# A change to a kernel

A Trainium2 kernel in raw Bass. Each change is traced through the code before it is run; then its result is given, and at the end why.

## The inputs

From the reference program:

~~~python
D_MODEL = 1024
BATCH = 1
SEQ = 512
DEPTH = 1
CTX_LEN = 256
GRID_W = 64
EPS = 1e-6
MIX_WIDTH = D_MODEL
GLA_WIDTH = MIX_WIDTH // 2
DIFF_WIDTH = MIX_WIDTH - GLA_WIDTH
GLA_HEADS = 4
GLA_DV = GLA_WIDTH // GLA_HEADS
GLA_DK = GLA_DV // 2
GLA_QK = GLA_HEADS * GLA_DK
GLA_GATE_RANK = 16
GLA_GATE_NORM = 16.0
GLA_CHUNK = 64
DIFF_HEADS = 4
DIFF_DV = DIFF_WIDTH // DIFF_HEADS
DIFF_DH = DIFF_DV // 2
ROPE_BASE = 10000.0
ROPE_AXIS_DIM = DIFF_DH // 2
Q_BLOCK = 128
FFN_HIDDEN = ((8 * D_MODEL // 3 + 255) // 256) * 256
IN_SIZES = (GLA_QK, GLA_QK, GLA_WIDTH, GLA_WIDTH, 2 * GLA_GATE_RANK, DIFF_WIDTH, DIFF_WIDTH, DIFF_WIDTH)
W_IN_COLS = sum(IN_SIZES)
POOL_WINDOWS = (2, 4, 8, 16)
N_POOL_GROUPS = len(POOL_WINDOWS)
POOL_GROUP_DIM = D_MODEL // 8
POOL_W = N_POOL_GROUPS * POOL_GROUP_DIM
FOX_HEADS = 8
FOX_HEAD_DIM = 64
FOX_W = FOX_HEADS * FOX_HEAD_DIM
OFF_POOL = 0
OFF_Q = OFF_POOL + POOL_W
OFF_K = OFF_Q + FOX_W
OFF_V = OFF_K + FOX_W
OFF_F = OFF_V + FOX_W
def setup_inputs(seed=0):
    out = dict(first_inputs(seed))
    for name, value in second_inputs(seed + 1).items():
        if name != "x":
            out[name + "_2"] = value
    return out
def setup_inputs(seed=0):
    import zlib
    import numpy as np
    out = dict(_drawn_inputs(seed))
    spreads = {}
    factors = {'b_mod': 3.4,
     'norm1_g': 7.922,
     'gla_gate_bias': 7.413,
     'gla_norm_g': 8.0,
     'diff_q_norm_g': 8.0,
     'diff_k_norm_g': 8.0,
     'diff_lambda_q': 7.992,
     'diff_lambda_k': 7.442,
     'diff_norm_g': 64.0,
     'norm2_g': 7.656,
     'conv_b_2': 64.0,
     'mix_pre_g_2': 8.0,
     'mix_post_g_2': 8.0,
     'b_forget_2': 4.08,
     'pool_scale_2': 8.0,
     'w_fox_br_2': 2.722,
     'xa_pre_g_2': 8.0,
     'xa_post_g_2': 26.093,
     'mem_g_2': 8.0,
     'ffn_pre_g_2': 8.0,
     'ffn_post_g_2': 28.455}
    for name, (base, spread) in spreads.items():
        noise = np.random.default_rng([zlib.crc32(name.encode()), seed]).standard_normal(out[name].shape)
        drawn = base * np.exp(spread * noise) if base else spread * noise
        out[name] = __import__('jax').numpy.asarray(drawn.astype(out[name].dtype))
    for name, factor in factors.items():
        out[name] = (out[name] * factor).astype(out[name].dtype)
    return out
~~~

## The kernel

This version passes the check below. Parts that the changes do not touch are left out, as marked.

~~~python
import itertools
import math
from collections import namedtuple
from contextlib import ExitStack
import numpy as np
import concourse.bass as bass
from concourse import mybir
F32 = mybir.dt.float32
F32R = mybir.dt.float32r
U8 = mybir.dt.uint8
ALU = mybir.AluOpType
ACT = mybir.ActivationFunctionType
AX = mybir.AxisListType
D = 1024
S = 512
# ... lines 16 to 35 left out
def weight_plan():
    plan = []
    def add(key, w, c0, cn, k0, nk, raw=False):
        plan.append((key, w, c0, cn, k0, nk, raw))
    def mt(key, w, c0, nk, cn=128):
# ... lines 41 to 57 left out
    for half in range(2):
# ... lines 59 to 91 left out
    for half in range(2):
# ... lines 93 to 109 left out
    def wait_ge(self, sem, value):
        if value > self.met.get(id(sem), 0):
            self.met[id(sem)] = value
            self.e.wait_ge(sem, value)
Sems = namedtuple("Sems", [
# ... lines 115 to 129 left out
    "fh", "yh", "sqh", "xo0",
    "uh", "ul", "rt", "rtv", "rq",
    "qmh", "qml",
# ... lines 133 to 138 stand in the diff
    def __getitem__(self, name):
        return self.value[name]
JOBS = (["x", "ctx"] + [f"dk{i}{p}" for i in range(4) for p in "xc"] + ["h0", "h1", "dq0", "dq1", "dq2", "h2",
        "h3", "dq3", "d0", "d1", "d2", "d3", "norm2", "mixpre", "mem", "mixpost", "xapre", "xapost0", "xapost1", "ffnpre", "ffnpost0",
        "ffnpost1"])
def build(nc, ap, out):
    ctx = ExitStack()
    plan = weight_plan()
    J = {p[0]: j for j, p in enumerate(plan)}
    NU = len(plan) - 16
    job = Order(JOBS)
    with ctx:
        def sem(name):
            return ctx.enter_context(nc.semaphore(name))
        def place(name, shape, dt, at):
            with ExitStack() as own:
                own.enter_context(nc.sbuf_tensor(name + "_at", [128, at // 4], F32))
                return own.enter_context(nc.sbuf_tensor(name, [128] + list(shape), dt))
# ... lines 157 to 175 left out
        modv = fix("modv", [48, 2])
        gsv = fix("gsv", [4, 8])
        small = fix("small", [64])
        sd = fix("statd", [32])
        tots = fix("tots", [48])
        W_AT = o
        W = fix("W", [512])
        R_AT = o
        R = [fix(f"R{i}", [512]) for i in range(2)]
        tmp = [fix(f"tmp{i}", [512]) for i in range(4)]
        XT0 = o
        xT = fix("xT", [8, 512])
        raw = [fix(f"raw{i}", [1024]) for i in range(4)]
        whi = [fix(f"whi{i}", [1024], F32R) for i in range(3)]
        wlo = [fix(f"wlo{i}", [1024], F32R) for i in range(3)]
        W0 = o
        WN = 212800 - 4 - W0
        pall = ctx.enter_context(nc.psum_tensor("pall", [128, 4096], F32))
        def work(name, shape, dt, kb):
            assert kb * KB + int(np.prod(shape)) * 4 <= WN, (name, kb, WN / KB)
            return place(name, shape, dt, W0 + int(kb * KB))
        def over_x(name, shape, kb):
            return place(name, shape, F32, XT0 + kb * KB)
        def bank(b, n=512, c=0):
            return pall[:, 512 * b + c:512 * b + c + n]
# ... lines 201 to 203 left out
        def f(a):
            return a.bitcast(F32)
# ... lines 206 to 242 left out
        S_ = work("S_", [2, 2, 4, 128], F32, 106)
# ... lines 244 to 254 left out
        Kl = [work(f"Kl{i}", [768], F32R, a + 3) for i, a in enumerate((94, 72))]
        Qh = [work(f"Qh{i}", [512], F32R, a + 6) for i, a in enumerate((94, 72))]
        Ql = [work(f"Ql{i}", [512], F32R, a + 8) for i, a in enumerate((94, 72))]
        mixh = work("mixh", [8, 512], F32R, 0)
        mixl = work("mixl", [8, 512], F32R, 16)
        EB = [(work(f"e0{i}", [768], F32, a), work(f"e1{i}", [768], F32, a + 3)) for i, a in enumerate((106, 112, 82))]
        PT = [work(f"PT{i}", [6, 128], F32, a) for i, a in enumerate((88, 91, 118))]
        acc = work("acc", [512], F32, 124)
# ... lines 263 to 268 stand in the diff
        h3l = work("h3l", [8, 512], F32R, 16)
        g3h = work("g3h", [8, 512], F32R, 32)
# ... lines 271 to 317 left out
        s_raw = [sem(f"s_raw{i}") for i in range(4)]
        s_m = [sem(f"s_m{i}") for i in range(13)]
# ... lines 320 to 322 left out
                  (pinv[:, :, :], "pinv")]
        CONST = 16 * len(consts)
# ... lines 325 to 336 stand in the diff
        gd_raw = raw[J_GD % 4][:, 0:256].rearrange("p (k c) -> p k c", c=32)
        NORMS = ([("A", 2 * k + c) for k, c in FIRST] + [("n2", i) for i in range(8)] + [("mixpre", i) for i in range(8)]
                 + [("mem", i) for i in range(8)])
        nt_at = Order(NORMS)
        by_pool = {("mixpre", i) for i in range(1, 8, 2)}
        ml_at = Order([n for n in NORMS if n not in by_pool])
        mlg_at = Order([n for n in NORMS if n in by_pool])
        def norm_done(name, i):
            return (s.mlg, mlg_at[name, i]) if (name, i) in by_pool else (s.ml, ml_at[name, i])
        turned = bank(6, 8).rearrange("p (t y c) -> p y t c", t=2, c=2)
# ... lines 347 to 363 stand in the diff
        at = {n: i % 8 for i, n in enumerate(fills)}
        parts = [("pb", 0, 0)]
# ... lines 366 to 368 left out
        for i, n in enumerate(p[:2] for p in parts if p[2] == 0):
# ... lines 370 to 372 left out
        fills = [("fb", m) for m in range(8)] + ["mem"] + [("mo", m) for m in range(8)] + ["mixpost", "xapre"] + [("mk", m) for m in range(4)]
# ... lines 374 to 379 left out
        fills = [("xo", m) for m in range(8)] + [("xoh", 6), ("xoh", 7), ("xapost", 0), ("xapost", 1), "ffnpre"]
        for half in range(2):
# ... lines 382 to 387 left out
        def ffn_bank(w, g, part, jj):
            return bank(at[w, 2 * part + jj]) if jj < 2 else bank(at[g[part], jj])
# ... lines 390 to 414 left out
        half_of = (slice(0, 256), slice(256, 512))
# ... lines 416 to 419 left out
        @block.sync
        def _(e):
# ... lines 422 to 428 stand in the diff
            for i in range(4):
                e.dma_start(xT[:, 2 * i:2 * i + 2, :], ap["x"][:, 2 * i:2 * i + 2, :]).then_inc(s_m[8 + i], 16)
            for n in range(16):
                j = NU + n
                src = ap["weights"][offs[j]:offs[j + 1]].rearrange("(p k c) -> p k c", p=128, c=256)
                e.dma_start(mod1[n][:, :, :], src).then_inc(s_m[n // 2], 16)
                if n == 7:
                    e.dma_start(cmT[:, 0:4, :], ap["ctx"][:, 0:4, :]).then_inc(s_m[12], 16)
# ... lines 437 to 444 left out
            for j in range(4, NU):
                load(j)
                for i in range(*DOT_LOADS.get(j, (0, 0))):
                    if i < 4:
                        w.wait_ge(s.mt, nt_at["A", 14])
# ... lines 450 to 454 left out
                    e.dma_start(dot_rows(i)[:, :], ap["wmod"][16 + i]).then_inc(s_m[4 + i % 4], 16)
            w.wait_ge(s.xo0, 2)
            e.dma_start(out[:, 0:2, half_of[0]], xT[:, 0:2, half_of[0]]).then_inc(s.out, 16)
            for k in range(0, 8, 2):
                w.wait_ge(s.xo, k + 2)
                e.dma_start(out[:, k:k + 2, half_of[1]], xT[:, k:k + 2, half_of[1]]).then_inc(s.out, 16)
            w.wait_ge(s.out, 16 * 8)
        @block.scalar
        def _(e):
            w = Waits(e)
            a = itertools.count(1).__next__
            table = ["silu"]
            made = [0]
            def use_exp():
                if table[0] != "exp":
                    e.preload_act_table_set("natural_log_exp_and_others")
# ... lines 471 to 488 stand in the diff
                use_exp()
                w.wait_ge(s.p_sum, k)
                if name in ("d0", "d1", "d2", "d3"):
                    e.activation(r, m, ACT.Ln, scale=1.0 / dim).then_inc(s.act, 1)
                else:
                    e.activation(r, m, ACT.Ln, bias=eps, scale=1.0 / dim).then_inc(s.act, 1)
                w.wait_ge(s.act, a())
                e.activation(r, r, ACT.Exp, scale=-0.5).then_inc(s.act, 1)
            def root_end(name, n, dim):
# ... lines 498 to 500 left out
                e.activation(W[:, 0:n], R[k % 2][:, 0:n], ACT.Square, scale=math.sqrt(0.5 / dim)).then_inc(s.root, 1)
# ... lines 502 to 517 left out
            def first_squares(ks):
                for k in ks:
                    w.wait_ge(s_m[8 + k // 2], 16)
                    e.activation(xsq[k][:, :], xT[:, k, :], ACT.Square).then_inc(s.sq, 1)
            def ctx_squares(ks):
                for k in ks:
                    w.wait_ge(*((s_m[12], 16) if k < 4 else (s.cm, 16)))
                    e.activation(csq[:, k, :], cmT[:, k, :], ACT.Square).then_inc(s.sq, 1)
            def first_hi(units):
                for k, c in units:
# ... lines 528 to 530 left out
                    e.activation((hch if c else hxh)[:, k, :], tmp[(at_ - 1) % 4][:, 0:n], ACT.Identity,
                                 bias=modv[:, k, c:c + 1]).then_inc(s.mh, 1)
# ... lines 533 to 720 left out
            def gate_silu():
                w.wait_ge(s.gq, 2 + 4)
                e.activation(rS[:, :, :], rS[:, :, :], ACT.Silu).then_inc(s.rsilu, 1)
                table[0] = "silu"
                use_exp()
# ... lines 726 to 833 left out
            e.activation(cbx2[:, :], cbx2[:, :], ACT.Silu).then_inc(s.cb, 1)
            table[0] = "silu"
            use_exp()
            for m in range(8):
                hi(J[("wo", m, 0)] + 2)
                w.wait_ge(s.xw, m + 1)
                if m == 1:
                    w.wait_ge(s.dfl, 4)
# ... lines 842 to 875 stand in the diff
                    hi(J[("f1d", half, m, 8)] + 2)
                    if half:
                        w.wait_ge(s.xw, 8 + 8 * half + m + 1)
                        if m == 1:
                            w.wait_ge(s.flo, 22)
                        square_of(1, m, xT[:, m, :])
                        e.activation(g3h[:, m, :], xT[:, m, :], ACT.Copy, scale=v("mix_pre_g_2", m)).then_inc(s.uh, 1)
            hi(J[("zv", 0)] + 2)
            root("mixpre", bank(at["mixpre"]), 512, D)
            for k in range(8):
                w.wait_ge(s.mt, nt_at["mixpre", k])
                e.activation(h3h[:, k, :], tmp[k % 4][:, :], ACT.Copy).then_inc(s.mh, 1)
# ... lines 888 to 900 left out
            e.activation(tmp[0][:, :], bank(at["zf"]), ACT.Identity, bias=bfr[:, 8:9]).then_inc(s.zfb, 1)
# ... lines 902 to 907 left out
            e.activation(tmp[1][:, :], tmp[1][:, :], ACT.Ln, bias=1.0).then_inc(s.zfl, 1)
# ... lines 909 to 1131 left out
            for half in range(2):
# ... lines 1133 to 1148 left out
                for m in range(8 if half == 0 else 6):
# ... lines 1150 to 1153 left out
                    else:
                        w.wait_ge(s.yn, 24 + m + 1)
                        if m == 1:
                            w.wait_ge(s.flo, 22 + 22)
# ... lines 1158 to 1170 left out
            for k in range(8):
                w.wait_ge(s.xs, k + 1)
                e.activation(xT[:, k, half_of[1]], bank(last_banks[k], 256), ACT.Copy).then_inc(s.xo, 1)
            for k in range(2, 8, 2):
                w.wait_ge(s.xo0, k + 2)
                e.dma_start(out[:, k:k + 2, half_of[0]], xT[:, k:k + 2, half_of[0]]).then_inc(s.out, 16)
        @block.vector
        def _(e):
            w = Waits(e)
            d = itertools.count(1).__next__
# ... lines 1181 to 1198 stand in the diff
                w.wait_ge(s.root, k)
                add = 0.0 if name in ("d0", "d1", "d2", "d3") else EPS * dim
                e.scalar_tensor_tensor(W[:, 0:n], m, add, W[:, 0:n], ALU.add, ALU.mult).then_inc(s.rsum, 1)
                w.wait_ge(s.rsum, k)
                e.scalar_tensor_tensor(r, W[:, 0:n], 1.5, r, ALU.subtract, ALU.mult, reverse0=True).then_inc(s.rstd, 1)
# ... lines 1204 to 1217 left out
            def first_mods(q):
                k = 2 * q
                w.wait_ge(s.mdt, q + 1)
                bias = v("b_mod", 0, 16).rearrange("p (y t) -> p y t", y=2)[:, :, k:k + 2].unsqueeze(3).to_broadcast([128, 2, 2, 2])
                to = modv[:, 0:16, :].rearrange("p (y t) c -> p y t c", y=2)[:, :, k:k + 2, :]
                e.tensor_tensor(to, turned, bias, ALU.add).then_inc(s.mdv, 1)
# ... lines 1224 to 1228 left out
            def first_norm(k, c):
                n = 256 if c else 512
                at_ = nt_at["A", 2 * k + c]
                w.wait_ge(s.ml, at_ - 4)
                e.scalar_tensor_tensor(tmp[(at_ - 1) % 4][:, 0:n], (cmT if c else xT)[:, k, :], gsv[:, c, k:k + 1],
                                       inv("ctx" if c else "x", n), ALU.mult, ALU.mult).then_inc(s.mt, 1)
# ... lines 1235 to 1288 left out
            def dots2(key):
                for i in range(*DOTS2[key]):
                    w.wait_ge(s_m[4 + i % 4], 16 * (i // 4 + 3))
                    w.wait_ge(s.cb, 2 if i < 16 else 3)
                    r = dot_rows(i)[:, :]
                    e.tensor_tensor_reduce(r, r, (cbx if i < 16 else cbx2)[:, :], 1.0, 0.0, ALU.mult, ALU.add,
                                           accum_out=modv[:, 16 + i, 0:1]).then_inc(s.md, 1)
            def gate(i):
                hp, z = i // 2, i % 2
                g1, g2 = G1[i % 2], G2[i % 2]
                F_ = Fc[:, z, hp, :]
# ... lines 1300 to 1303 left out
                last = win(F_)[:, :, 127]
# ... lines 1305 to 1318 left out
            def level_gaps(i):
# ... lines 1320 to 1324 left out
                F_, E_ = pr(Fc[:, 0, hp, 0:512]), pr(Fc[:, 1, hp, 0:512])
# ... lines 1326 to 1342 left out
            def mod_bias(m, n):
                w.wait_ge(s.md, m + n - 16)
                e.tensor_tensor(modv[:, m:m + n, 0], modv[:, m:m + n, 0], v("b_mod", m, n), ALU.add).then_inc(s.mod2, 1)
# ... lines 1346 to 1371 left out
            def state(i):
# ... lines 1373 to 1378 left out
                for k in range(1, 5):
                    to = own if k == 1 else S_[:, z, hp, order[k + 1], :]
# ... lines 1381 to 1578 left out
            w.wait_ge(s.mod2, 1)
            for m in range(8):
# ... lines 1581 to 1585 left out
                dots2(("wo", m, 0))
            lo(J[("f1w", 0)] + 2)
            mod_bias(24, 16)
            w.wait_ge(s.mod2, 2)
            e.scalar_tensor_tensor(gsv[:, 2, :], modv[:, 32:40, 0], 1.0, v("norm2_g", 0, 8), ALU.add,
                                   ALU.mult).then_inc(s.mod2, 1)
# ... lines 1592 to 1604 stand in the diff
                if k:
                    second_rest(k - 1)
            second_rest(7)
            def gain_rest(u0, h_, l_, gain, k):
# ... lines 1609 to 1636 stand in the diff
                                           ALU.add).then_inc(s.xw, 1)
                    if half:
# ... lines 1639 to 1641 left out
            def pre_norm(name, gain, h_, l_, units=()):
                for k in range(9):
                    if k < 8:
# ... lines 1645 to 1647 left out
                        e.scalar_tensor_tensor(tmp[k % 4][:, :], xT[:, k, :], v(gain, k), r, ALU.mult, ALU.mult).then_inc(s.mt, 1)
                    if k and (name, k - 1) not in by_pool:
                        w.wait_ge(s.mh, nt_at[name, k - 1])
                        e.tensor_tensor(l_[:, k - 1, :], tmp[(k - 1) % 4][:, :], f(h_[:, k - 1, :]), ALU.subtract).then_inc(s.ml, 1)
# ... lines 1652 to 1727 left out
            for t in range(18):
                todo = parts_of(t)
                both = (2 * t, 2 * t + 1)
# ... lines 1731 to 1987 left out
        def _(e):
# ... lines 1989 to 2079 left out
            head_low(1)
            head_low(2)
            def norm_rest(name, h_, l_):
# ... lines 2083 to 2088 stand in the diff
                    p = Pb[i % 4][:, 0:128 * (qt + 1)]
                    c = 4 * (i % 4)
                    w.wait_ge(s.drec, 32 + i + 1)
# ... lines 2092 to 2101 left out
        def _(e):
            w = Waits(e)
            freed = {b: [] for b in range(8)}
            def fill(b):
                for sem_, value in freed[b]:
                    w.wait_ge(sem_, value)
# ... lines 2108 to 2114 stand in the diff
                    j = J[key]
                    a, b = unit(j)
                    for kk in range(plan[j][5]):
                        ready(k)
                        for o_, xh, xl in outs:
                            e.matmul(o_, a[:, kk, :], xh(k), start=(k == 0), stop=False)
                            e.matmul(o_, a[:, kk, :], xl(k), start=False, stop=False)
                            mm = e.matmul(o_, b[:, kk, :], xh(k), start=False, stop=(k == nk - 1))
                        k += 1
                        if kk == plan[j][5] - 1:
                            mm.then_inc(s.used, 1)
                        if between and k in between:
                            between[k]()
# ... lines 2128 to 2141 left out
            def tokens(name, k, banks, xh, xl, ready, between=None):
                j = J[(name, k)]
                a, b = unit(j)
                for kk in range(2):
                    for i, o_ in enumerate(banks):
# ... lines 2147 to 2149 left out
                        h_, l_ = xh(k + kk, i), xl(k + kk, i)
# ... lines 2151 to 2290 left out
            def turn_keys(i):
# ... lines 2292 to 2295 left out
                for k, win_ in enumerate(windows[z][:5]):
                    to = bank(6, 128, 128 * k) if k < 4 else bank(7, 128)
# ... lines 2298 to 2301 left out
            def state(i):
# ... lines 2303 to 2307 left out
                for k, win_ in enumerate(windows[z][:5]):
                    to = bank(6, 128, 128 * k) if k < 4 else bank(7, 128)
# ... lines 2310 to 2315 left out
            def item(j):
# ... lines 2317 to 2335 left out
                if k == 0:
                    w.wait_ge(s.lmul, 7 * hp + MG)
                    for lev in range(1, MG + 1):
                        t = level_at(7 * hp + lev - 1)[2]
                        b = 64 >> (lev - 1)
                        for c in range(0, 512, 2 * b):
                            for kc_, qc in ((c, c + b), (c + b, c)):
                                for sub in range(2):
                                    p = slice(64 * sub, 64 * sub + 64)
                                    to = bank(6 + sub)[kc_ % 128:kc_ % 128 + b, qc:qc + b]
# ... lines 2346 to 2553 left out
            for m in range(3, 8):
                b = wo_bank[m]
                fill(b)
                gemm([("wo", m, 0)], [(bank(b), lambda k: mixh[:, k, :], lambda k: mixl[:, k, :])], mix_ready)
                freed[b] = [(s.xw, m + 1)]
            square_sums(0, "norm2", 7)
# ... lines 2560 to 2565 stand in the diff
                    fill(at["f1w", 0])
                    keep_clock(22, bank(at["f1w", 0]), a[:, 0, 0:128], a[:, 0, :])
# ... lines 2568 to 2579 stand in the diff
                    b = at["f1d", half, m]
                    fill(b)
                    gemm([("f1d", half, m, 0), ("f1d", half, m, 8)],
                         [(bank(b), lambda k: fh[:, k, :], lambda k: fl[:, k, :])], hidden_ready, nk=11)
# ... lines 2584 to 2607 left out
            w.wait_ge(*lo_done(J_ZF))
# ... lines 2609 to 2644 left out
            def part(g, m, k0):
                b = at[g, m]
                a, c = unit(J[(g, m, 0)])
                xh, xl, nk = (pmh, pml, 4) if g == "pb" else (h3h, h3l, 8)
# ... lines 2649 to 2889 left out
            def half_wide(n):
# ... lines 2891 to 2894 left out
                for i in range(4):
                    o_ = at["f2w", i]
# ... lines 2897 to 2902 left out
                o_ = at["ffnpre"]
# ... lines 2904 to 2928 left out
            def half_part(m, k0, sub):
# ... lines 2930 to 2932 left out
                to = half_bank[m, sub]
# ... lines 2934 to 3033 left out
    for _, w, c0, cn, k0, nk, _ in weight_plan():
# ... lines 3035 to 3060 left out
~~~

## The check

Each version is built for the chip and then run in the instruction-level simulator with its race detector on. The run must end, and the outputs must be finite and agree with the reference within bounds. A version can fail by a data race, a semaphore race, a deadlock, NaN or inf, wrong values, a read of memory that it has not written, or a refusal by the build. The simulator fills memory that was never written with NaN and refuses most reads of bytes that still belong to an earlier tile.

## Change 1, to the kernel above

~~~diff
--- before.py
+++ after.py
@@ -133,6 +133,7 @@
     "sil", "fmul", "fhi", "flo", "ca", "cv",
     "idb", "cth", "vf", "vm", "zfb", "zfl", "plt", "plh", "pll", "pm", "sg", "mr", "gadd", "meh", "mel",
 ])
+Seven = namedtuple("Seven", ["sum", "hi", "lo", "done", "copy", "add", "tsum", "thi", "tlo"])
 class Order:
     def __init__(self, names):
         self.value = {n: i + 1 for i, n in enumerate(names)}
@@ -263,6 +264,12 @@
         DG = work("DG", [512], F32, 104)
         h2h = work("h2h", [8, 512], F32R, 32)
         h2l = work("h2l", [8, 512], F32R, 48)
+        n2 = work("n2", [8, 512], F32, 92)
+        t_sum = [work(f"t_sum{i}", [4, 256], F32, 70 + 4 * i) for i in range(4)]
+        t_hi = [work(f"t_hi{i}", [4, 256], F32R, a) for i, a in enumerate((24, 16, 114))] + [h2h[:, 0:4, 256:512]]
+        t_lo = [work(f"t_lo{i}", [4, 256], F32R, a) for i, a in enumerate((28, 20, 118))] + [h2l[:, 0:4, 256:512]]
+        t_bias = tots[:, 0:4]
+        w_sum = [work(f"w_sum{i}", [512], F32, a) for i, a in enumerate((108, 122))]
         fh = work("fh", [11, 512], F32R, 64)
         fl = work("fl", [11, 512], F32R, 86)
         h3h = work("h3h", [8, 512], F32R, 0)
@@ -325,12 +332,56 @@
         offs = [0]
         for (_, _, _, cn, _, nk, _) in plan:
             offs.append(offs[-1] + 128 * cn * nk)
+        seven = Seven(s_m[0], s_m[1], s_m[2], s_m[3], s_m[8], s_m[9], s_m[10], s_m[11], s_m[12])
+        begun = Seven(32, 32, 32, 32, 16, 16, 16, 16, 16)
+        PAIRS = range(20)
+        RUN = (J[("f1g", 2, 0)], J[("f1g", 11, 0)])
+        RUN_END = (J[("f1d", 0, 0, 0)], J[("f1d", 1, 0, 0)])
+        RUN_P = (0, 63, 140)
+        paired = {J[(g, q + 2, 0)] for q in PAIRS for g in ("f1g", "f1u")}
+        nth = [j + 1 - sum(1 for i in paired if i < j) for j in range(len(plan))]
+        def slot(j):
+            if j < RUN[0]:
+                return j % 3
+            if j < RUN[1]:
+                return (j - RUN_END[0] + RUN[0] + 2) % 3
+            return (j - RUN_END[1] + slot(RUN[1] - 3)) % 3
+        def part_slot(p):
+            r = int(p >= RUN_P[1])
+            return (p - RUN_P[r] + 2 * slot(RUN[r] - 3)) % 6
+        def factor(p):
+            h = part_slot(p)
+            c = slice(512 * (h % 2), 512 * (h % 2) + 512)
+            return whi[h // 2][:, c], wlo[h // 2][:, c]
+        def part_free(p):
+            r = int(p >= RUN_P[1])
+            n = p - RUN_P[r]
+            return (s.used, nth[RUN[r] - 3 + n // 2]) if n < 6 else (seven.done, begun.done + p - 5)
+        def slot_free(j):
+            for r in range(2):
+                if RUN_END[r] <= j < RUN_END[r] + 3:
+                    return seven.done, begun.done + 1 + max(p for p in range(RUN_P[r], RUN_P[r + 1]) if part_slot(p) // 2 == slot(j))
+            return s.used, nth[j - 3] if j >= 3 else 0
+        def raw_free(j):
+            if j in paired:
+                q = (j - RUN[0]) // 2 if j < RUN[1] else 9 + (j - RUN[1]) // 2
+                u = (j - RUN[j >= RUN[1]]) % 2
+                return seven.lo, begun.lo + 7 * q + 6 + u
+            return lo_done(j)
+        def pair_raw(q):
+            return [raw[J[(g, q + 2, 0)] % 4] for g in ("f1g", "f1u")]
+        def pair_landed(q):
+            return [(s_raw[j % 4], 16 * (j // 4 + 1)) for j in (J[("f1g", q + 2, 0)], J[("f1u", q + 2, 0)])]
+        def part_source(q, i):
+            g, u_ = pair_raw(q)
+            return (g[:, 0:512], g[:, 512:1024], w_sum[q % 2][:, :], g[:, 0:512], u_[:, 0:512], g[:, 512:1024],
+                    u_[:, 512:1024])[i]
         def lo_done(j):
-            return s.lo_v, j + 1
+            return s.lo_v, nth[j]
         def cols(j):
             return plan[j][3] * plan[j][5]
         J_ZF = J[("zf",)]
-        zf_h, zf_l = [t[J_ZF % 3].rearrange("p (k g c) -> p k g c", k=8, c=8) for t in (whi, wlo)]
+        zf_h, zf_l = [t[slot(J_ZF)].rearrange("p (k g c) -> p k g c", k=8, c=8) for t in (whi, wlo)]
         zf_raw = raw[J_ZF % 4][:, 0:64].rearrange("p (k c) -> p k c", c=8).unsqueeze(2).to_broadcast([128, 8, 16, 8])
         J_GD = J[("gd", 0)]
         gd_w = whi[J_GD % 3].rearrange("p (k g c) -> p k g c", k=8, c=32)
@@ -347,17 +398,18 @@
         xsq = [tmp[0], tmp[1], tmp[2], tmp[3], acc, W, R[0], R[1]]
         DOTS2 = {("gqk", 6): (0, 4), ("gd", 0): (4, 8), ("gv", 0): (8, 12), ("gv", 2): (12, 16)}
         DOTS2 |= {("wo", m, 0): (16 + m, 17 + m) for m in range(8)}
-        DOTS2 |= {("f1u", 3 + m, 0): (24 + m, 25 + m) for m in range(8)}
+        DOTS2 |= {("f1d", 0, m, 0): (24 + m, 25 + m) for m in range(8)}
         DOT_LOADS = {6: (0, 4), 7: (4, 8), 8: (8, 12), 9: (12, 16), J["wo", 6, 0]: (16, 20), J["wo", 7, 0]: (20, 21)}
-        DOT_LOADS |= {J["f1w", 2 * k]: (21 + k, 22 + k) for k in range(3)} | {J["f1g", 2 + m, 0]: (24 + m, 25 + m) for m in range(8)}
+        DOT_LOADS |= {J["f1w", 2 * k]: (21 + k, 22 + k) for k in range(3)} | {J["f1g", 2 + m, 0]: (24 + m, 25 + m) for m in range(4)}
+        DOT_LOADS |= {J["f1d", 0, 3 + m, 0]: (28 + m, 29 + m) for m in range(4)}
         def dot_rows(i):
             return (mraw if i < 16 else mraw2 if i < 24 else mraw3)[i % 4]
         fills = []
         for half in range(2):
             fills += [("f1w", i) for i in range(4)] if half == 0 else []
             for j in range(11 * half + (0 if half else 2), 11 * half + 11):
-                fills += [("f1g", j), ("f1u", j)]
-            fills += [("f1d", half, m) for m in range(8)]
+                fills += [("f1g", j), ("f1u", j), ("f1b", j)]
+            fills += [("f1d", half, m) for m in range(-4 * half, 8)]
         fills += ["mixpre"] + [("zv", i) for i in range(4)] + ["zf", ("zq", 0), ("zk", 0), "ci"]
         fills += [(n, i) for i in range(1, 4) for n in ("zq", "zk")] + [("zu", i) for i in range(4)]
         fills += [("gp", 0)] + [("pw", i) for i in range(4)]
@@ -422,7 +474,7 @@
             w = Waits(e)
             def load(j):
                 if j >= 4:
-                    w.wait_ge(*lo_done(j - 4))
+                    w.wait_ge(*raw_free(j - 4))
                 src = ap["weights"][offs[j]:offs[j + 1]].rearrange("(p n) -> p n", p=128)
                 e.dma_start(raw[j % 4][:, 0:cols(j)], src).then_inc(s_raw[j % 4], 16)
             e.dma_start(ident[:, :], ap["ident"]).then_inc(s.cc, 16)
@@ -471,18 +523,20 @@
                     table[0] = "exp"
             def hi(upto):
                 for j in range(made[0], min(upto + 1, NU)):
+                    if j in paired:
+                        break
                     w.wait_ge(s_raw[j % 4], 16 * (j // 4 + 1))
-                    w.wait_ge(s.used, j - 2)
+                    w.wait_ge(*slot_free(j))
                     if j == J_GD:
                         e.activation(gd_w[:, :, 0:3, :], gd_raw.unsqueeze(2).to_broadcast([128, 8, 3, 32]),
                                      ACT.Copy).then_inc(s.hi, 1)
                     elif j == J_ZF:
                         e.activation(zf_h, zf_raw, ACT.Copy).then_inc(s.hi, 1)
                     else:
-                        e.activation(whi[j % 3][:, 0:cols(j)], raw[j % 4][:, 0:cols(j)], ACT.Copy).then_inc(s.hi, 1)
+                        e.activation(whi[slot(j)][:, 0:cols(j)], raw[j % 4][:, 0:cols(j)], ACT.Copy).then_inc(s.hi, 1)
                     made[0] = j + 1
             def used(key):
-                w.wait_ge(s.used, J[key] + 1)
+                w.wait_ge(s.used, nth[J[key]])
             def root_start(name, m, n, dim):
                 k = job[name]
                 r = R[k % 2][:, 0:n]
@@ -842,34 +896,97 @@
                 square_of(0, m, xT[:, m, :])
             hi(J[("f1w", 0)] + 2)
             root("norm2", bank(7), 512, D)
-            def split_norm(name, h_, bias=None):
-                for k in range(8):
-                    w.wait_ge(s.mt, nt_at[name, k])
-                    if bias is None:
-                        e.activation(h_[:, k, :], tmp[k % 4][:, :], ACT.Copy).then_inc(s.mh, 1)
-                    else:
-                        e.activation(h_[:, k, :], tmp[k % 4][:, :], ACT.Identity, bias=bias(k)).then_inc(s.mh, 1)
-            split_norm("n2", h2h, lambda k: modv[:, 24 + k, 0:1])
+            for k in range(8):
+                w.wait_ge(s.mt, nt_at["n2", k])
+                e.activation(h2h[:, k, :], n2[:, k, :], ACT.Identity, bias=modv[:, 24 + k, 0:1]).then_inc(s.mh, 1)
+            def part_hi(q, i):
+                p = 7 * q + i
+                w.wait_ge(*part_free(p))
+                if i in (0, 1, 6):
+                    w.wait_ge(*pair_landed(q)[i // 6])
+                else:
+                    w.wait_ge(seven.sum, begun.sum + 4 * q + (2, 3, 1, 4)[i - 2])
+                e.activation(factor(p)[0], part_source(q, i), ACT.Copy).then_inc(seven.hi, 1)
+            def pair_copy(q, i):
+                chain, both = bank(at["f1u", q + 2], 256), bank(at["f1b", q + 2], 256)
+                w.wait_ge(seven.done, begun.done + 7 * q + (1, 3, 4, 5)[i])
+                if q:
+                    w.wait_ge(seven.add, begun.add + 3 * q - 3 + (1, 3, 2, 2)[i])
+                to = (W[:, 0:256], W[:, 256:512], R[0][:, 0:256], R[0][:, 256:512])[i]
+                e.activation(to, both if i == 2 else chain, ACT.Copy).then_inc(seven.copy, 1)
+            def t_high(i):
+                w.wait_ge(seven.tsum, begun.tsum + i + 1)
+                if i == 0 or i == 3:
+                    if i:
+                        used(("f1w", 6))
+                    e.activation(t_hi[i][:, :, :], t_sum[i][:, :, :], ACT.Copy).then_inc(seven.thi, 1)
+                    return
+                if i == 2:
+                    w.wait_ge(s.mod2, 4)
+                for k in range(4):
+                    e.activation(t_hi[i][:, k, :], t_sum[i][:, k, :], ACT.Identity,
+                                 bias=modv[:, 28 + k, 0:1] if i == 1 else t_bias[:, k:k + 1]).then_inc(seven.thi, 1)
+            def gate_silu(jj):
+                if jj >= 2:
+                    w.wait_ge(seven.add, begun.add + 3 * (jj - 2) + 3)
+                    e.activation(tmp[jj % 2][:, :], tmp[jj % 2][:, :], ACT.Silu).then_inc(s.sil, 1)
+                else:
+                    used(("f1w", 6))
+                    e.activation(tmp[jj % 2][:, :], bank(at["f1w", jj]), ACT.Silu).then_inc(s.sil, 1)
+            def hidden_hi(jj):
+                w.wait_ge(s.fmul, jj + 1)
+                if jj == 3:
+                    w.wait_ge(seven.tlo, begun.tlo + 10)
+                if jj == 11:
+                    used(("f1d", 0, 7, 8))
+                e.activation(fh[:, jj % 11, :], tmp[2 + jj % 2][:, :], ACT.Copy).then_inc(s.fhi, 1)
             for half in range(2):
-                for jj in range(11 * half, 11 * half + 11):
-                    j = jj - 11 * half
-                    if jj == 0:
-                        hi(J[("f1w", 6)] + 2)
-                        used(("f1w", 6))
-                    if jj >= 2:
-                        hi(J[("f1g", jj, 0)] + 2)
-                        used(("f1g", jj, 0))
-                    w.wait_ge(s.fmul, jj - 1)
-                    if jj == 0:
-                        w.wait_ge(s.ml, ml_at["n2", 7])
-                    e.activation(tmp[jj % 2][:, :], ffn_bank("f1w", ("f1g", "f1u"), 0, jj), ACT.Silu).then_inc(s.sil, 1)
-                    table[0] = "silu"
-                    if jj >= 2:
-                        hi(J[("f1u", jj, 0)] + 2)
-                    w.wait_ge(s.fmul, jj + 1)
-                    if jj == 11:
-                        used(("f1d", 0, 7, 8))
-                    e.activation(fh[:, j, :], tmp[2 + jj % 2][:, :], ACT.Copy).then_inc(s.fhi, 1)
+                first, last = ((0, 8), (9, 19))[half]
+                if half == 0:
+                    hi(J[("f1w", 6)])
+                    e.preload_act_table_set("silu_and_others")
+                    t_high(0)
+                table[0] = "silu"
+                for q in range(first, last + 1):
+                    part_hi(q, 0)
+                    if q >= first + 2:
+                        hidden_hi(q)
+                    if q > first:
+                        pair_copy(q - 1, 1)
+                    if q == 1:
+                        hidden_hi(0)
+                    part_hi(q, 1)
+                    if q == 0:
+                        t_high(1)
+                        t_high(2)
+                    if q > first:
+                        pair_copy(q - 1, 2)
+                    if q == 1:
+                        hidden_hi(1)
+                    part_hi(q, 2)
+                    if q > first:
+                        pair_copy(q - 1, 3)
+                    part_hi(q, 3)
+                    part_hi(q, 4)
+                    part_hi(q, 5)
+                    if q > first:
+                        gate_silu(q - 1 + 2)
+                    pair_copy(q, 0)
+                    part_hi(q, 6)
+                    if q == 0:
+                        t_high(3)
+                        gate_silu(0)
+                        gate_silu(1)
+                made[0] = RUN_END[half]
+                hidden_hi(last + 1)
+                pair_copy(last, 1)
+                pair_copy(last, 2)
+                hi(RUN_END[half])
+                pair_copy(last, 3)
+                hi(RUN_END[half] + 1)
+                gate_silu(last + 2)
+                hi(RUN_END[half] + 2)
+                hidden_hi(last + 2)
                 if half:
                     use_exp()
                 for m in range(8):
@@ -1181,18 +1298,20 @@
             made = [0]
             def lo(upto):
                 for j in range(made[0], min(upto + 1, NU)):
-                    w.wait_ge(s.hi, j + 1)
+                    if j in paired:
+                        break
+                    w.wait_ge(s.hi, nth[j])
                     n = cols(j)
                     if j == J_GD:
                         e.tensor_tensor(gd_w[:, :, 3, :], gd_raw, f(gd_w[:, :, 0, :]), ALU.subtract).then_inc(s.lo_v, 1)
                     elif j == J_ZF:
                         e.tensor_tensor(zf_l, zf_raw, f(zf_h), ALU.subtract).then_inc(s.lo_v, 1)
                     else:
-                        e.tensor_tensor(wlo[j % 3][:, 0:n], raw[j % 4][:, 0:n], f(whi[j % 3][:, 0:n]),
+                        e.tensor_tensor(wlo[slot(j)][:, 0:n], raw[j % 4][:, 0:n], f(whi[slot(j)][:, 0:n]),
                                         ALU.subtract).then_inc(s.lo_v, 1)
                     made[0] = j + 1
             def used(key):
-                w.wait_ge(s.used, J[key] + 1)
+                w.wait_ge(s.used, nth[J[key]])
             def newton(name, m, n, dim):
                 k = job[name]
                 r = R[k % 2][:, 0:n]
@@ -1592,13 +1711,12 @@
             newton("norm2", bank(7), 512, D)
             def second_norm(k):
                 r = inv("norm2")
-                w.wait_ge(s.ml, ml_at["n2", k] - 4 if k >= 4 else 0)
                 w.wait_ge(s.xw, k + 1)
                 w.wait_ge(s.mod2, 3)
-                e.scalar_tensor_tensor(tmp[k % 4][:, :], xT[:, k, :], gsv[:, 2, k:k + 1], r, ALU.mult, ALU.mult).then_inc(s.mt, 1)
+                e.scalar_tensor_tensor(n2[:, k, :], xT[:, k, :], gsv[:, 2, k:k + 1], r, ALU.mult, ALU.mult).then_inc(s.mt, 1)
             def second_rest(k):
                 w.wait_ge(s.mh, nt_at["n2", k])
-                e.scalar_tensor_tensor(h2l[:, k, :], tmp[k % 4][:, :], modv[:, 24 + k, 0:1], f(h2h[:, k, :]), ALU.add,
+                e.scalar_tensor_tensor(h2l[:, k, :], n2[:, k, :], modv[:, 24 + k, 0:1], f(h2h[:, k, :]), ALU.add,
                                        ALU.subtract).then_inc(s.ml, 1)
             for k in range(8):
                 second_norm(k)
@@ -1609,28 +1727,123 @@
                 w.wait_ge(s.uh, u0 + k + 1)
                 e.scalar_tensor_tensor(l_[:, k, :], xT[:, k, :], v(gain, k), f(h_[:, k, :]), ALU.mult,
                                        ALU.subtract).then_inc(s.ul, 1)
+            def pair_sum(q, i):
+                g, u_ = pair_raw(q)
+                s2 = w_sum[q % 2][:, :]
+                if i == 0:
+                    for landed in pair_landed(q):
+                        w.wait_ge(*landed)
+                    m = e.tensor_tensor(u_[:, 0:512], g[:, 0:512], u_[:, 0:512], ALU.subtract)
+                elif i == 1:
+                    w.wait_ge(seven.sum, begun.sum + 4 * q + 1)
+                    if q >= 2:
+                        w.wait_ge(seven.lo, begun.lo + 7 * (q - 2) + 3)
+                    m = e.tensor_tensor(s2, u_[:, 512:1024], u_[:, 0:512], ALU.subtract)
+                elif i == 2:
+                    w.wait_ge(seven.sum, begun.sum + 4 * q + 2)
+                    w.wait_ge(seven.lo, begun.lo + 7 * q + 1)
+                    m = e.tensor_tensor(g[:, 0:512], s2, g[:, 0:512], ALU.add)
+                else:
+                    w.wait_ge(seven.sum, begun.sum + 4 * q + 2)
+                    w.wait_ge(seven.lo, begun.lo + 7 * q + 2)
+                    m = e.tensor_tensor(g[:, 512:1024], g[:, 512:1024], s2, ALU.subtract)
+                m.then_inc(seven.sum, 1)
+            def part_lo(q, i):
+                p = 7 * q + i
+                w.wait_ge(seven.hi, begun.hi + p + 1)
+                h_, l_ = factor(p)
+                e.tensor_tensor(l_, part_source(q, i), f(h_), ALU.subtract).then_inc(seven.lo, 1)
+            def pair_add(q, i):
+                jj = q + 2
+                b = at["f1b" if i else "f1g", jj]
+                w.wait_ge(seven.copy, begun.copy + 4 * q + (1, 4, 2)[i])
+                w.wait_ge(*((s.flo, jj - 1) if i == 1 else (s.fmul, jj - 1)))
+                if i == 1:
+                    m = e.tensor_tensor(tmp[2 + jj % 2][:, 256:512], R[0][:, 0:256], R[0][:, 256:512], ALU.add)
+                else:
+                    c = half_of[i // 2]
+                    w.wait_ge(seven.done, begun.done + 7 * q + (2, 0, 6)[i])
+                    m = e.tensor_tensor(tmp[jj % 2][:, c], bank(b, 256), W[:, c], ALU.add)
+                m.then_inc(seven.add, 1)
+            def pair_mul(q):
+                jj = q + 2
+                t, sl = tmp[2 + jj % 2], tmp[jj % 2]
+                w.wait_ge(s.sil, jj + 1)
+                w.wait_ge(seven.add, begun.add + 3 * q + 2)
+                e.tensor_tensor(t[:, 256:512], sl[:, 256:512], t[:, 256:512], ALU.mult)
+                w.wait_ge(seven.done, begun.done + 7 * q + 7)
+                e.tensor_tensor(t[:, 0:256], sl[:, 0:256], bank(at["f1u", jj], 256), ALU.mult).then_inc(s.fmul, 1)
+            def hidden_lo(jj):
+                w.wait_ge(s.fhi, jj + 1)
+                e.tensor_tensor(fl[:, jj % 11, :], tmp[2 + jj % 2][:, :], f(fh[:, jj % 11, :]), ALU.subtract).then_inc(s.flo, 1)
+            def t_low(i):
+                if i == 0 or i == 3:
+                    w.wait_ge(seven.thi, begun.thi + (1, 0, 0, 10)[i])
+                    if i:
+                        used(("f1w", 6))
+                    e.tensor_tensor(t_lo[i][:, :, :], t_sum[i][:, :, :], f(t_hi[i][:, :, :]), ALU.subtract).then_inc(seven.tlo, 1)
+                    return
+                for k in range(4):
+                    w.wait_ge(seven.thi, begun.thi + 4 * i - 2 + k)
+                    e.scalar_tensor_tensor(t_lo[i][:, k, :], t_sum[i][:, k, :], modv[:, 28 + k, 0:1] if i == 1 else t_bias[:, k:k + 1],
+                                           f(t_hi[i][:, k, :]), ALU.add, ALU.subtract).then_inc(seven.tlo, 1)
             for half in range(2):
-                for jj in range(11 * half, 11 * half + 11):
-                    j = jj - 11 * half
-                    if jj == 0:
-                        lo(J[("f1w", 6)] + 2)
-                    if jj >= 2:
-                        lo(J[("f1g", jj, 0)] + 2)
-                        lo(J[("f1u", jj, 0)] + 2)
-                    if 3 <= jj <= 10:
-                        dots2(("f1u", jj, 0))
-                    used(("f1u", jj, 0) if jj >= 2 else ("f1w", 6))
-                    w.wait_ge(s.sil, jj + 1)
-                    t = tmp[2 + jj % 2][:, :]
-                    w.wait_ge(s.flo, jj - 1)
-                    e.tensor_tensor(t, tmp[jj % 2][:, :], ffn_bank("f1w", ("f1g", "f1u"), 1, jj), ALU.mult).then_inc(s.fmul, 1)
-                    w.wait_ge(s.fhi, jj + 1)
-                    e.tensor_tensor(fl[:, j, :], t, f(fh[:, j, :]), ALU.subtract).then_inc(s.flo, 1)
+                first, last = ((0, 8), (9, 19))[half]
                 if half == 0:
-                    mod_bias(40, 8)
-                    w.wait_ge(s.mod2, 4)
+                    e.tensor_tensor(t_bias, modv[:, 28:32, 0], modv[:, 24:28, 0], ALU.subtract).then_inc(s.mod2, 1)
+                    lo(J[("f1w", 6)])
+                pair_sum(first, 0)
+                if half == 0:
+                    t_low(0)
+                for q in range(first, last + 1):
+                    part_lo(q, 0)
+                    pair_sum(q, 1)
+                    if q > first:
+                        pair_add(q - 1, 0)
+                    part_lo(q, 1)
+                    if q == 1:
+                        hidden_lo(0)
+                    pair_sum(q, 2)
+                    pair_sum(q, 3)
+                    if q == 0:
+                        t_low(1)
+                        t_low(2)
+                    part_lo(q, 2)
+                    if q >= first + 2 or q == 1:
+                        hidden_lo(q)
+                    part_lo(q, 3)
+                    if q > first:
+                        pair_add(q - 1, 1)
+                    part_lo(q, 4)
+                    if q > first:
+                        pair_add(q - 1, 2)
+                    if q < last:
+                        pair_sum(q + 1, 0)
+                    part_lo(q, 5)
+                    if q > first:
+                        pair_mul(q - 1)
+                    part_lo(q, 6)
+                    if q == 0:
+                        t_low(3)
+                        for jj in range(2):
+                            w.wait_ge(s.sil, jj + 1)
+                            e.tensor_tensor(tmp[2 + jj][:, :], tmp[jj][:, :], bank(at["f1w", 2 + jj]), ALU.mult).then_inc(s.fmul, 1)
+                made[0] = RUN_END[half]
+                pair_add(last, 0)
+                hidden_lo(last + 1)
+                pair_add(last, 1)
+                lo(RUN_END[half])
+                pair_add(last, 2)
+                lo(RUN_END[half] + 1)
+                pair_mul(last)
+                lo(RUN_END[half] + 2)
+                hidden_lo(last + 2)
                 for m in range(8):
                     lo(J[("f1d", half, m, 8)] + 2)
+                    if half == 0:
+                        dots2(("f1d", 0, m, 0))
+                        mod_bias(40 + m, 1)
+                        w.wait_ge(s.mod2, 5 + m)
                     used(("f1d", half, m, 8))
                     w.wait_ge(s.xw, 8 + 8 * half)
                     e.scalar_tensor_tensor(xT[:, m, :], bank(at["f1d", half, m]), modv[:, 40 + m, 0:1], xT[:, m, :], ALU.mult,
@@ -2083,6 +2296,13 @@
                 for k in range(1, 8, 2):
                     w.wait_ge(s.mh, nt_at[name, k])
                     e.tensor_tensor(l_[:, k, :], tmp[k % 4][:, :], f(h_[:, k, :]), ALU.subtract).then_inc(s.mlg, 1)
+            w.wait_ge(s.mt, nt_at["n2", 7])
+            e.tensor_tensor(t_sum[0][:, :, :], n2[:, 0:4, 256:512], n2[:, 0:4, 0:256], ALU.subtract).then_inc(seven.tsum, 1)
+            w.wait_ge(seven.tsum, begun.tsum + 1)
+            e.tensor_tensor(t_sum[1][:, :, :], n2[:, 4:8, 256:512], t_sum[0][:, :, :], ALU.subtract).then_inc(seven.tsum, 1)
+            e.tensor_tensor(t_sum[2][:, :, :], n2[:, 4:8, 256:512], n2[:, 0:4, 256:512], ALU.subtract).then_inc(seven.tsum, 1)
+            w.wait_ge(seven.tsum, begun.tsum + 2)
+            e.tensor_tensor(t_sum[3][:, :, :], n2[:, 4:8, 0:256], t_sum[1][:, :, :], ALU.subtract).then_inc(seven.tsum, 1)
             norm_rest("mixpre", h3h, h3l)
             for i, h, qt in fox_units:
                 if i in fox_pool:
@@ -2108,7 +2328,7 @@
             def unit(j):
                 _, _, _, cn, _, nk, _ = plan[j]
                 w.wait_ge(*lo_done(j))
-                return [t[j % 3][:, 0:cn * nk].rearrange("p (k c) -> p k c", c=cn) for t in (whi, wlo)]
+                return [t[slot(j)][:, 0:cn * nk].rearrange("p (k c) -> p k c", c=cn) for t in (whi, wlo)]
             def gemm(keys, outs, ready, nk=8, between=None):
                 k = 0
                 for key in keys:
@@ -2560,6 +2780,33 @@
             def second_ready(k):
                 w.wait_ge(s.ml, ml_at["n2", k])
             h2 = (lambda k: h2h[:, k, :], lambda k: h2l[:, k, :])
+            block_of = lambda k, c: (h2h[:, k:k + 4, c], h2l[:, k:k + 4, c])
+            moving = (block_of(0, half_of[0]), block_of(4, half_of[0]), (t_hi[1], t_lo[1]), (t_hi[0], t_lo[0]), (t_hi[2], t_lo[2]), block_of(4, half_of[1]), (t_hi[3], t_lo[3]))
+            def seven_products(q):
+                jj = q + 2
+                bg, bu, bb = at["f1g", jj], at["f1u", jj], at["f1b", jj]
+                chain, c11, c12 = bank(bu, 256), bank(bg, 256), bank(bb, 256)
+                fill(bg)
+                fill(bu)
+                fill(bb)
+                for i, o_ in enumerate((chain, c11, chain, c12, chain, c12, chain)):
+                    p = 7 * q + i
+                    a, b = factor(p)
+                    w.wait_ge(seven.lo, begun.lo + p + 1)
+                    w.wait_ge(seven.tlo, begun.tlo + (0, 0, 5, 1, 9, 0, 10)[i])
+                    if i in (2, 4, 5, 6):
+                        w.wait_ge(seven.copy, begun.copy + 4 * q + {2: 1, 4: 2, 5: 3, 6: 4}[i])
+                    xh, xl = moving[i]
+                    for k in range(4):
+                        c = slice(128 * k, 128 * k + 128)
+                        goes_on = i in (2, 4, 5, 6)
+                        e.matmul(o_, a[:, c], xh[:, k, :], start=(k == 0 and not goes_on), stop=False, skip_group_check=goes_on)
+                        e.matmul(o_, a[:, c], xl[:, k, :], start=False, stop=False, skip_group_check=goes_on)
+                        mm = e.matmul(o_, b[:, c], xh[:, k, :], start=False, stop=(k == 3), skip_group_check=goes_on)
+                    mm.then_inc(seven.done, 1)
+                freed[bg] = [(seven.add, begun.add + 3 * q + 1)]
+                freed[bb] = [(seven.add, begun.add + 3 * q + 3)]
+                freed[bu] = [(s.fmul, jj + 1)]
             for half in range(2):
                 if half == 0:
                     a, _ = unit(J["f1w", 0])
@@ -2568,12 +2815,8 @@
                     wide("f1w", [at["f1w", i] for i in range(4)], *h2, second_ready)
                     for i in range(4):
                         freed[at["f1w", i]] = [((s.sil, s.fmul)[i // 2], i % 2 + 1)]
-                for jj in range(2 if half == 0 else 11, 11 * half + 11):
-                    for i, g in enumerate(("f1g", "f1u")):
-                        b = at[g, jj]
-                        fill(b)
-                        gemm([(g, jj, 0)], [(bank(b),) + h2], second_ready)
-                        freed[b] = [((s.sil, s.fmul)[i], jj + 1)]
+                for q in range(9 * half, 9 + 11 * half):
+                    seven_products(q)
                 def hidden_ready(k):
                     w.wait_ge(s.flo, 11 * half + k + 1)
                 for m in range(8):
~~~

### Trace

1. The hunks, in order.
- `Seven`: names for nine counters.
- New buffers `n2` (92 to 108 KiB), `t_sum` (70, 74, 78, 82), `t_hi` (24, 16, 114, part of `h2h`), `t_lo` (28, 20, 118, part of `h2l`), `t_bias` in `tots`, `w_sum` (108, 122).
- `seven` reuses `s_m[0..3]` and `s_m[8..12]` with offsets `begun`; `nth`, `slot`, `part_slot`, `part_free`, `slot_free`, `raw_free` renumber weight slots and counts.
- `DOTS2`, `DOT_LOADS` move; `fills` gains `f1b` banks and four padding entries.
- Sync `load` waits on `raw_free`.
- Scalar: `hi`, `used`, norm2 from `n2`, `part_hi`, `pair_copy`, `t_high`, `gate_silu`, `hidden_hi`.
- Vector: `lo`, `second_norm`, `pair_sum`, `part_lo`, `pair_add`, `pair_mul`, `hidden_lo`, `t_low`, `mod_bias` per m.
- GpSimd: four `t_sum` ops. Tensor: `unit`, `seven_products`.

2. Do the `begun` offsets match? `s_m[n // 2]` gets two DMAs of 16 for n = 0..15, so `s_m[0..3]` stand at 32. `s_m[8..11]` get one x load each and `s_m[12]` one ctx load: 16. Dot loads use `s_m[4 + i % 4]` only. The offsets agree.

3. Space. `W0` needs the left-out fixed buffers, so `WN` cannot be formed. The highest new end is `w_sum[1]` at 124 KiB, below `acc` ending at 126 KiB, which satisfies the same assert.

4. `nth`. `paired` holds 40 units; `hi` and `lo` break on them, and `made[0] = RUN_END[half]` skips them. For unpaired j, `nth[j]` counts unpaired units up to j, which matches the increments of `s.hi`, `s.lo_v`, `s.used`. `raw_free` for q: g is last read by part 5 (`lo` value 7q+6), u by part 6 (7q+7). The vector sums on them precede those parts through `seven.sum` and `seven.hi`. Closed.

5. Slots, half 0. RUN_END[0] = RUN[0]+18, so `slot(RUN_END[0])` = (RUN[0]+2) % 3. With a = RUN[0] % 3, `slot(RUN[0]-3)` = a, parts use `(p + 2a) % 6`; p = 60, 61, 62 give 2a, 2a+1, 2a+2. Slot (a+2) % 3 holds parts with p % 6 in {4, 5}, last p = 59, so the wait is `done` 32+60. `part_free` for p < 6 waits on the unit that held slot a + n//2, and later on `done` p−5, the completion of part p−6. Half 1: j − RUN_END[1] restarts at `slot(RUN[1]-3)`, and `slot_free` takes the maximum over 63..139. The two halves are consistent.

6. Algebra. G1, G2, U1, U2 are weight halves in k; X11 = h2[0:4, first], X21 = h2[4:8, first], X12, X22 the second columns. S1 = G1−U1 in u[0:512], S2 = U2−S1, then g[0:512] = S2+G1, g[512:] = G2−S2. T0 = X12−X11, T1 = X22−T0 (bias of k 4..7), T2 = X22−X12 (`t_bias`), T3 = X21−T1 (biases cancel). Products: P0 = G1X11, P1 = G2X21, P2 = S2T1, P3 = (S2+G1)T0, P4 = S1T2, P5 = (G2−S2)X22, P6 = U2T3.
- Gate first: P1+P0, from `c11` plus W[0:256]. Correct.
- Gate second: copy 1 = P0+P2, `c12` = P3+P5. Sum = G1X11 + S2X22 + G1T0 + G2X22 − S2X22 = G1X12 + G2X22. Correct.
- Up first: P0+P2+P4+P6 = G1X11 + U2X21 − S1(T1−T2), T1−T2 = X11, giving U1X11 + U2X21. Correct.
- Up second: copy 2 (P3, before i=5) + copy 3 (P0+P2+P4). The U2 terms give U2(T1+T0) = U2X22; the rest is G1X12 − S1(X22 − T2) = U1X12. Correct.

7. PSUM. `start=True` occurs for i = 0, 1, 3 in three distinct banks; the Trainium skill, page "PSUM — Partial Sum Buffer", says later matmuls without the first flag add where the bits are set, and reads do not change them. Writes to `chain` at i = 2, 4, 6 wait for copies 1, 2, 4; i = 5 waits for copy 3. Copies wait `done` 1, 3, 4, 5. Copy 3 reads `chain` while P5 writes `c12`: different banks. `pair_add(q,2)` waits `done` 6, `pair_mul` waits 7. Bank reuse goes through `freed`. No collision appears.

8. Deadlock, trip q = 0 and 1. P2 needs `tlo` 5, from `t_low(1)`, issued before `part_lo(0,2)`; `pair_copy(0,0)` needs only P0. `part_hi(0,6)` waits `done` 33, met. `t_high(3)` waits `used(("f1w",6))`. `seven_products(0)` banks: at = 4, 5, 6; q = 1 uses 7, 0, 1, of which 0 and 1 are freed by `sil` 1, 2, issued at the end of q = 0. q = 2 uses 2, 3, 4, freed by `fmul` 1, 2 and add 1. `hidden_hi(q)` needs `fmul` q+1 = `pair_mul(q-2)`, done in vector trip q−1, which needs `gate_silu(q)` from scalar trip q−1. `pair_copy(q-1,1)` waits add of pair q−2, issued in trip q−1. `dots2` for i = 28..31 needs loads after `load(f1d,0,3+m,0)`; with two units per m that is unit RUN_END+6+2m, needing `lo` of RUN_END+2+2m. `dots2` at m' = m+4 comes far later. `mod2` counts: t_bias is 4, `mod_bias` gives 5+m. No cycle.

9. Same-engine hazards in `pair_mul`. The first op writes `t[:, 256:512]` without an increment; the second increments `fmul`. `hidden_hi` reads all of `t` after `fmul`. Does completion of the second imply the first? The Trainium skill, page "PSUM — Partial Sum Buffer", gives VectorE a strict FIFO queue, which is issue order; the completion rule of the detector is left unseen. Open risk.

10. `gate_silu(0)` writes `tmp[0]`; the removed `s.ml` wait protected norm2 readers of `tmp`, which now read `n2`. Other users (`square_of`, lines left out) precede `root("norm2")`. `pair_add(0,1)` waits `s.flo` 1 for `tmp[2]`; `pair_add(1,1)` waits 2. `pair_add(q,0)` waits `fmul` q+1, freeing `tmp[jj % 2]`. W and R[0] writes: `pair_copy(0,0)` follows P0, hence newton.

11. Overlays. `fh[0..2]` covers 64 to 70; `fh[3]` (70 to 72) hits `t_sum[0]`, guarded by `tlo` 10, which all four lows have reached when counted in order. `fl[3]` starts at 92, over `n2`, whose vector readers and GpSimd readers precede `tlo` 10. `t_hi[3]` overwrites `h2h[0:4, 256:512]` after `used(("f1w",6))` and after `second_rest` through that GEMM; `moving` reads k 0..3 only in the first half. `t_lo[3]` likewise. `t_hi[0,1]` over `mixl` follow the `wo` GEMMs via `xw` and `mt`. `n2` at 92 to 108 and `t_hi[2]` at 114 overlay `mraw2`/`mraw3` only if those lie there; their placement is left out. The shift of later dot loads suggests `mraw3` is live throughout.

12. `t_bias` read at `t_low(2)` follows `thi`, which follows `mod2` 4. GpSimd `t_sum[1]` waits `tsum` 1; op 2 is independent; the wait for 18 could be read as met by either op if they finish out of order, a small risk. GpSimd touches SBUF only. `t_sum[0]` writes follow `mt` at n2 7. `pair_add` uses one PSUM input each.

13. Weighing. No printed line gives a certain fault: counts, slots, banks and algebra close. The riskiest new access is the ScalarE read of `t[:, 256:512]`, closed only by `then_inc(s.fmul, 1)` on the following vector op; next come the unseen overlays and precision of the differenced products. The forecast is a pass, with a data race as the chief alternative.

Verdict before the run: it passes the check (chance of passing: 57 in 100).

### Result

The version passed the check. It also gave the right result on a Trainium2 chip.

## Why change 1 passed

A near version failed with a data race:

~~~text
PsumBankConflict: PSUM bank conflict (core 0): DVE READ(pall) and the earlier PE WRITE(pall) both use PSUM bank 4, partitions 0-31, and nothing orders them: the earlier instruction is PE instruction #2025 and engine DVE is only synchronized with PE instructions through #2001.
Prior Instruction I-9486 :  PE Matmult out=[dt.float32@pall_set+2304:[[4096, 128], [1, 256]]] in=[dt.float32r@t_hi0_set+768:[[1024, 128], [1, 256]], dt.float32r@wlo2_set+896:[[1024, 128], [1, 128]]] start_tensor_calc=False stop_tensor_calc=True tile_size=(128, 128) tile_position=(0, 0)  update:S[s_m3]++1
[cut]
~~~

From that version to this one (the hunks that bear on the fault; one other is left out):

~~~diff
--- before.py
+++ after.py
@@ -409,6 +409,6 @@
             fills += [("f1w", i) for i in range(4)] if half == 0 else []
             for j in range(11 * half + (0 if half else 2), 11 * half + 11):
-                fills += [("f1g", j), ("f1u", j)]
-            fills += [("f1d", half, m) for m in range(8)]
+                fills += [("f1g", j), ("f1u", j), ("f1b", j)]
+            fills += [("f1d", half, m) for m in range(-4 * half, 8)]
         fills += ["mixpre"] + [("zv", i) for i in range(4)] + ["zf", ("zq", 0), ("zk", 0), "ci"]
         fills += [(n, i) for i in range(1, 4) for n in ("zq", "zk")] + [("zu", i) for i in range(4)]
@@ -909,5 +909,5 @@
                 e.activation(factor(p)[0], part_source(q, i), ACT.Copy).then_inc(seven.hi, 1)
             def pair_copy(q, i):
-                chain, both = bank(at["f1u", q + 2], 256), bank(at["f1g", q + 2], 256, 256)
+                chain, both = bank(at["f1u", q + 2], 256), bank(at["f1b", q + 2], 256)
                 w.wait_ge(seven.done, begun.done + 7 * q + (1, 3, 4, 5)[i])
                 if q:
@@ -1752,6 +1756,7 @@
             def pair_add(q, i):
                 jj = q + 2
-                b = at["f1g", jj]
+                b = at["f1b" if i else "f1g", jj]
                 w.wait_ge(seven.copy, begun.copy + 4 * q + (1, 4, 2)[i])
+                w.wait_ge(*((s.flo, jj - 1) if i == 1 else (s.fmul, jj - 1)))
                 if i == 1:
                     m = e.tensor_tensor(tmp[2 + jj % 2][:, 256:512], R[0][:, 0:256], R[0][:, 256:512], ALU.add)
@@ -1759,5 +1764,5 @@
                     c = half_of[i // 2]
                     w.wait_ge(seven.done, begun.done + 7 * q + (2, 0, 6)[i])
-                    m = e.tensor_tensor(tmp[jj % 2][:, c], bank(b)[:, c], W[:, c], ALU.add)
+                    m = e.tensor_tensor(tmp[jj % 2][:, c], bank(b, 256), W[:, c], ALU.add)
                 m.then_inc(seven.add, 1)
             def pair_mul(q):
@@ -2780,8 +2785,9 @@
             def seven_products(q):
                 jj = q + 2
-                bg, bu = at["f1g", jj], at["f1u", jj]
-                chain, c11, c12 = bank(bu, 256), bank(bg, 256), bank(bg, 256, 256)
+                bg, bu, bb = at["f1g", jj], at["f1u", jj], at["f1b", jj]
+                chain, c11, c12 = bank(bu, 256), bank(bg, 256), bank(bb, 256)
                 fill(bg)
                 fill(bu)
+                fill(bb)
                 for i, o_ in enumerate((chain, c11, chain, c12, chain, c12, chain)):
                     p = 7 * q + i
@@ -2799,5 +2805,6 @@
                         mm = e.matmul(o_, b[:, c], xh[:, k, :], start=False, stop=(k == 3), skip_group_check=goes_on)
                     mm.then_inc(seven.done, 1)
-                freed[bg] = [(seven.add, begun.add + 3 * q + 3)]
+                freed[bg] = [(seven.add, begun.add + 3 * q + 1)]
+                freed[bb] = [(seven.add, begun.add + 3 * q + 3)]
                 freed[bu] = [(s.fmul, jj + 1)]
             for half in range(2):
~~~

The tightest place is the PSUM layout in `seven_products`. The gate's second token half, `c12`, is written by the products at i = 3 and i = 5, while VectorE reads the first half, `c11`, in `pair_add(q, 0)` after only `seven.done` 7q+2.

In the near version `c12 = bank(bg, 256, 256)` shared a bank with `c11`. The message shows this: a PE write at `pall_set+2304`, that is 4 × 512 + 256, with moving operand `t_hi0`, which is `moving[3]`. The gap from #2001 to #2025 is 24 instructions, two products of 12 matmuls, from the end of i = 1 to the end of i = 3. The DVE reader is cut off; it is likely `pair_add(q, 0)`.

The deciding rule comes from the message and from the Trainium skill, page "PSUM — Partial Sum Buffer": two engines in one bank and quadrant collide even on disjoint columns. That page gives the same harm on a chip; no chip run of the near version is shown.

This version adds `("f1b", j)` to `fills` and sets `c12 = bank(bb, 256)`. No product writes `bg` after i = 1. The VectorE read of `bb` waits for `seven.done` 7q+6; the ScalarE read waits for 7q+4, and the product at i = 5 waits for that copy. `fill(bb)` and `freed[bb]` at `seven.add` 3q+3 order the reuse.

The trace in hindsight. The forecast was right. Step 7 decided it: three distinct banks, with each reader behind its `done` or `copy` wait.

Step 12 is false in "`pair_add` uses one PSUM input each": `pair_add(q, 1)` adds two halves of `R[0]` and has no PSUM input. At most one holds, so nothing changes.

Step 13 ranked the `t[:, 256:512]` read as riskiest, whereas the near version broke on the shared bank. The pass shows the detector raised nothing on the doubts of steps 9 and 12 or on the overlays; it does not prove completion order on the chip. Steps 3, 8, 10 and 11 rested on left-out lines.

To carry over. When a change splits one matmul output into column halves that finish at different times, check that no half is read by ScalarE or VectorE while TensorE still writes another half of the same PSUM bank; disjoint columns do not separate them.
